# A change to a kernel

A Trainium2 kernel in raw Bass. Each change is traced through the code before it is run; then its result is given, and at the end why.

## The inputs

From the reference program:

~~~python
D_MODEL = 1024
BATCH = 1
SEQ = 256
DEPTH = 2
CTX_LEN = 256
GRID_W = 64
MLA_HEADS = 8
MLA_NOPE = 64
MLA_ROPE = 32
MLA_V = 64
MLA_QK = MLA_NOPE + MLA_ROPE
Q_LORA = 768
KV_LORA = 256
NA_HEADS = 8
NA_DIM = 64
NA_KH = 8
NA_KW = 16
D_FF = 4 * D_MODEL
N_BRANCH = 2
ROPE_BASE = 10000.0
ROPE_PAIRS = MLA_ROPE // 4
EPS = 1e-6
Q_BLOCK = 128
OFF_CQ = N_BRANCH * D_MODEL
OFF_CKV = OFF_CQ + Q_LORA
OFF_KR = OFF_CKV + KV_LORA
OFF_NA = OFF_KR + MLA_ROPE
IN_COLS = OFF_NA + 3 * NA_HEADS * NA_DIM
N_MEM = 256
GROUP_WIDTH = 512
D_MIX = 4 * GROUP_WIDTH
NORM_EPS = 1e-6
RET_HEADS = 4
RET_HEAD_DIM = 128
RET_CHUNK = 128
SSD_HEADS = 8
SSD_HEAD_DIM = 64
SSD_GROUPS = 2
SSD_STATE = 128
SSD_CONV = 4
SSD_CHUNK = 128
SSD_BC = SSD_GROUPS * SSD_STATE
SSD_CONV_DIM = GROUP_WIDTH + 2 * SSD_BC
SSD_NORM_GROUP = GROUP_WIDTH // SSD_GROUPS
DT_MIN = 1e-3
DT_MAX = 1e-1
A_INIT_MIN = 1.0
A_INIT_MAX = 16.0
SB_HEADS = 4
SB_HEAD_DIM = 128
SB_BLOCK = 128
MEM_HEADS = 4
MEM_HEAD_DIM = 128
def setup_inputs(seed=0):
    out = dict(first_inputs(seed))
    for name, value in second_inputs(seed + 1).items():
        if name != "x":
            out[name + "_2"] = value
    return out
def setup_inputs(seed=0):
    import zlib
    import numpy as np
    out = dict(_drawn_inputs(seed))
    spreads = {}
    factors = {'g_qa': 8.0,
     'g_mla_q': 8.0,
     'g_mla_k': 8.0,
     'g_na_q': 8.0,
     'g_na_k': 8.0,
     'rpb': 8.0,
     'pre_norm_g_2': 2.781,
     'post_norm_g_2': 4.782,
     'conv_b_2': 4.294,
     'd_skip_2': 200.0,
     'ssd_norm_g_2': 18.338,
     'mem_norm_g_2': 8.0}
    for name, (base, spread) in spreads.items():
        noise = np.random.default_rng([zlib.crc32(name.encode()), seed]).standard_normal(out[name].shape)
        drawn = base * np.exp(spread * noise) if base else spread * noise
        out[name] = jnp.asarray(drawn.astype(out[name].dtype))
    for name, factor in factors.items():
        out[name] = (out[name] * factor).astype(out[name].dtype)
    return out
~~~

## The kernel

This version passes the check below. Parts that the changes do not touch are left out, as marked.

~~~python
from contextlib import ExitStack
import numpy as np
import concourse.bass as bass
from concourse import mybir
F32 = mybir.dt.float32
ALU = mybir.AluOpType
ACT = mybir.ActivationFunctionType
AXX = mybir.AxisListType.X
P = 128
D, L, T, TC = 1024, 2, 256, 256
KT = D // P
TT = T + TC
QL, KVL, NH, NOPE, ROPE, VD = 768, 256, 8, 64, 32, 64
QK = NOPE + ROPE
ND = 64
FF = 4 * D
EPS = 1e-6
RING, SLOT = 5, 2048
BANKS = 8
W2 = 384
# ... lines 21 to 26 stand in the diff
GATES = [4, 5, 6, 7, 0, 1, 2, 3] + list(range(8, 16))
ADA = 24
FIRST = 8
COLUMN_CHUNKS, ROW_CHUNKS = (4, 5, 0, 1, 2), (6, 7, 3)
AFTER = {("cq", 4): 1, ("ckv", 0): 1, ("kr",): 1, ("nq", 1): 1, ("nq", 3): 1, ("nk", 1): 1, ("nk", 3): 1, ("uk", 3): 1,
         }
ROWS = 2 * FIRST + 8
GROUP = 3
GT = 8
NG = FF // P // GT
SPLIT = ("g1", "mo", "no", "g2", "out", "ff1", "ff2")
F32R = mybir.dt.float32r
RAW = 3
SMALL, SMALL_RAW, SMALL_HI = 1024, 6, 4
PLAIN2 = ("memk", "memv", "row", "uk", "uv")
SPLIT2 = ("cq", "ckv", "kr", "nq", "nk", "nv", "uq", "dt", "xbc", "rq", "rk", "sq", "sk", "mq", "rv", "sv", "gate", "out2")
PROJ2 = ([t for i in range(4) for t in (("xbc", 2 * i), ("sq", i), ("xbc", 2 * i + 1), (("rv", "sv")[i // 2], i % 2))]
         + [t for i in range(4) for t in (("rq", i), ("sk", i))] + [("dt",)]
         + [t for i in range(4) for t in (("rk", i), ("mq", i))])
C_CQ, C_CKV, C_KR, C_NA = 2 * D, 2 * D + QL, 2 * D + QL + KVL, 2 * D + QL + KVL + ROPE
(O_RQ, O_RK, O_RV, O_RG, O_XBC, O_Z, O_DT, O_SQ, O_SK, O_SV, O_SG, O_MQ, O_MG, _) = np.cumsum(
    [0, 512, 512, 512, 512, 1024, 512, 8, 512, 512, 512, 512, 512, 512]).tolist()
def weight_entries():
    out = []
    late = [2 * FIRST]
    def add(key, src, l, k0, nk, cols):
        out.append((key, src, l, k0, nk, cols))
        if l == 0 and src != "w_ada":
            for _ in range(AFTER.get((key[0], *key[2:]), 0)):
                j = late[0]
                late[0] += 1
                add(("row", 0, j), "w_ada", 0, 0, KT, range(P * j, P * j + P))
    def halves(key, src, l, nk, cols):
        for a in range(2):
            add((*key, a), src, l, P * (nk // 2) * a, nk // 2, cols)
    for l in range(L):
# ... lines 63 to 69 left out
        for i in range(2):
            add(("ckv", l, i), "w_in", l, 0, KT, range(C_CKV + P * i, C_CKV + P * i + P))
# ... lines 72 to 75 left out
        for i in range(NH // 2):
# ... lines 77 to 79 left out
        add(("uv", l), "w_ukv", l, 0, 2, [P * h + NOPE + e for h in range(NH) for e in range(VD)])
        for h in range(NH):
            add(("uq", l, h), "w_uq", l, 0, 6, range(QK * h, QK * h + QK))
# ... lines 83 to 101 left out
    starts = {"dt": O_DT, "xbc": O_XBC, "rq": O_RQ, "rk": O_RK, "sq": O_SQ, "sk": O_SK, "mq": O_MQ, "rv": O_RV, "sv": O_SV}
# ... lines 103 to 148 left out
def ring_slots(chunks):
    out, small, held, big, pairs = [], {}, [], {}, {}
    for i, (entries, _) in enumerate(chunks):
# ... lines 152 to 166 left out
        needed = i + (10 if entries[0][0] in (("xbc", 1, 0), ("sq", 1, 0)) else 9 if entries[0][0][0] in ("uk", "uv") else 0)
# ... lines 168 to 192 left out
def program(nc, dram, numbers):
    chunks, place = weight_chunks()
    ctx = ExitStack()
    with ctx:
# ... lines 197 to 210 left out
        def event(name, *key):
            assert not numbers or (name, *key) in numbers, (name, *key)
            return sem(name), numbers.get((name, *key), 1)
        def buffers(ring_name, items):
            rings[ring_name], freed[ring_name] = items, [None] * len(items)
        def take(eng, ring_name, key, until, among=None):
# ... lines 217 to 256 left out
        lowrank = sb("lowrank", [P, 4096])
# ... lines 258 to 311 left out
        ckv = lowrank[:, 3072:4096].rearrange("p (k t) -> p k t", k=2)
        bias = lowrank[:, :].rearrange("p (q h k) -> p q h k", q=2, h=NH)
        yg = lowrank[:, :].rearrange("p (k t) -> p k t", k=KT)
        mq = wide[:, 0:4096].rearrange("p (h t) -> p h t", h=NH)
        mk = wide[:, 4096:8192].rearrange("p (h t) -> p h t", h=NH)
# ... lines 317 to 325 left out
        mv = wide[:, 12288:14336].rearrange("p (t e) -> p t e", t=4)
        nv = wide[:, 14336:16384].rearrange("p (t e) -> p t e", t=4)
        heads1 = {"mq": mq, "mk": mk, "nq": nq, "nk": nk, "cq": cq, "ckv": ckv}
# ... lines 329 to 337 left out
        for name in ("rq", "rk", "sq", "sk", "mq", "memk"):
# ... lines 339 to 373 left out
        def tile_index(l, g, u):
            return 16 * [t[0] for t in groups(l)].index(g[0]) + u
# ... lines 376 to 386 left out
        def groups(l):
            mla = lambda hd: (hd, slice(0, QK))
            na = lambda hd: (hd // 2, slice(ND * (hd % 2), ND * (hd % 2) + ND))
            out = [("mla", mq, mk, mv, mla, TC, 4, 0)]
            if l == 0:
                out.append(("mlac", mq, mk, mv, mla, 0, 2, 0))
# ... lines 393 to 397 left out
        def _(pe):
            used = {"chunk": -1, "open": set()}
            def next_bank(*key, until, among=None):
                return take(pe, "bank", key, until, among)
            def weights(*key):
                i, off, nk, w = place[key]
                if i != used["chunk"]:
                    used["chunk"] = i
                    pe.wait_ge(*event(loaded(i), i))
                used["open"].add(i)
                slot = (small if slots[i][0] > 1 else ring)[:, slots[i][1], :]
                return slot[:, off:off + nk * w].rearrange("p (k w) -> p k w", k=nk)
# ... lines 410 to 432 left out
            def full(ins, *key, more=False):
                ins.then_inc(*signal("psum_full", *key))
                for i in used["open"]:
                    seen[("chunk_used", i)] = ("psum_full", *key)
                if not more:
                    used["open"] = set()
# ... lines 439 to 477 left out
            def head_sum(name, i, l, w):
                if name in ("nq", "nk"):
                    return sum_squares((name, i), l, 1, w, pair)
                ps = next_bank("ss", (name, i), l, until=("rs_log", (name, i), l))
                s = given("sq", ((name, i), l, 0))
                pe.wait_ge(*event("squared", (name, i), l, 0))
                mm = pe.matmul(ps[0:QK, 0:w], ones[0:QK, 0:QK], s[0:QK, 0:w], start=True, stop=True)
                full(mm, "ss", (name, i), l)
            def rotate(key, src, until):
                ps = next_bank(*key, until=until)
                mm = pe.matmul(ps[NOPE:QK, 0:T], c("rot")[NOPE:QK, :], src, start=True, stop=True)
                full(mm, *key)
            def nv_tile(l, i, t):
                ps = next_bank("nv", l, i, t, until=("v_copied", "nv", l, i, t))
# ... lines 492 to 499 left out
            def split_values(name, l, lw, i):
                banks = [next_bank(name, l, i, t, until=("v_copied", name, l, i, t)) for t in range(2)]
# ... lines 502 to 601 left out
            for l in range(L):
                t0 = q0(l)
                cw = TT - t0
# ... lines 605 to 609 left out
                for k in range(KT):
# ... lines 611 to 613 left out
                    last = [split_product(banks[i][:, 0:cw], group_w[i], k, h_hi1[:, k, t0:TT], h_lo1[:, k, t0:TT], KT)
# ... lines 615 to 617 left out
                    if l == 0 and k == 2:
                        turn_modulation(0, 2)
                for i in range(GROUP):
                    full(last[i], "cq", l, i, more=i < GROUP - 1)
                def project(name, i, c0):
                    ps = next_bank(name, l, i, until=(copied_by(name, l), name, l, i))
                    full(split_linear(ps[:, 0:TT - c0], (name, l, i), h_hi1[:, :, c0:TT], h_lo1[:, :, c0:TT], None),
                         name, l, i)
                def project_heads(name, c0, behind=None):
                    for i in range(5):
                        if i < 4:
                            project(name, i, c0)
                        if i == 0 and behind:
                            behind()
                        if i and not (behind and i == 4):
                            head_sum(name, i - 1, l, TT - c0)
                def project_keys(behind=None):
                    for k in range(KT):
                        pe.wait_ge(*event("h_lo", "n1", l, len(streams(l)) - KT + k))
                    project("ckv", 0, 0)
                    if behind:
                        behind()
                    project("ckv", 1, 0)
                    ps = next_bank("kr", l, 0, until=("copied", "kr", l, 0))
                    full(split_linear(ps[0:QK, :], ("kr", l), h_hi1, h_lo1, None), "kr", l, 0)
                for i in range(GROUP, 6):
                    project("cq", i, t0)
                if l == 0:
                    project_keys()
                    sum_squares("cq", l, 6, cw)
                    sum_squares("ckv", l, 2, TT)
                    project_heads("nq", t0)
                else:
                    project_heads("nq", t0, lambda: sum_squares("cq", l, 6, cw))
                    project_keys(lambda: head_sum("nq", 3, l, cw))
                    sum_squares("ckv", l, 2, TT)
# ... lines 654 to 668 stand in the diff
                for i in range(NH):
                    if i < NH:
                        ps = next_bank("mq", l, i, until=("copied", "mq", l, i))
                        w = split_weights(("uq", l, i))
                        for k in range(6):
                            if i == 0:
# ... lines 675 to 695 stand in the diff
                        hd, qt = head_tile(gname, u)
                        a, r = rows(hd)
                        q = qcol + P * qt
                        if gname[:3] == "mla":
                            pe.wait_ge(*event("roped", "mq", l, u // 2))
                            pe.wait_ge(*event("k_ready", l, u // 2))
                        else:
                            pe.wait_ge(*event("normed", ("nk", 3), l, 0))
                        return pe.matmul(ps[:, 0:P * nk], qs[r, a, q:q + P], ks[r, a, 0:P * nk], start=True, stop=True)
                    def value(ps, pair, turned, ks):
                        for i, t in [(0, t) for t in range(4)] + ([(1, t) for t in range(4)] if gname[0] == "n" else []):
                            pe.wait_ge(*event("v_copied", "mv" if gname[0] == "m" else "nv", l, i, t))
                        for k in ks:
                            for a in range(2):
                                v = VD * (2 * pair + a)
                                mm = pe.matmul(ps[VD * a:VD * a + VD, 0:T], vs[:, k, v:v + VD],
                                               turned[:, a, k, :], start=k == 0, stop=k == nk - 1)
                        return mm
                    return [((gname, l), u, nk, score, value) for u in range(2 * NH)]
                h_hi, h_lo = (h_parts[:, a, :, t0:TT] for a in range(2))
                gate_hi = h_hi1[:, :, t0:TT]
                b_hi, b_lo = (b_parts[:, a, :, t0:TT] for a in range(2))
                def turn_tile(name, n, hi, lo, by, ready=None):
                    ps = next_bank(name, l, n, until=(by, name, l, n))
                    full(split_linear(ps[:, 0:cw], (name, l, n), hi, lo, ready if n == 0 else None), name, l, n)
                gate_bank = [None]
                def gate_step(i):
                    n, step = divmod(i - FILL_FROM[l], FILL_STEPS[l])
                    if not 0 <= n < KT:
                        return
                    if step == 0:
                        gate_bank[0] = next_bank("g1", l, n, until=("gate_exp", "g1", l, n), among=GATE_BANKS)
                    w = split_weights(("g1", l, n))
                    at = KT // FILL_STEPS[l]
                    for k in range(at * step, at * step + at):
                        if n == 0:
                            pe.wait_ge(*event("h_lo", "h", l, k))
                        mm = split_product(gate_bank[0][:, 0:cw], w, k, gate_hi[:, k, :], h_lo[:, k, :], KT)
# ... lines 734 to 740 left out
                for n in range(KT if l else KT - 2):
                    ps = next_bank("out", l, n, until=("x_attn", l, n))
                    full(split_linear(ps[:, 0:cw], ("out", l, n), yg_hi[:, :, t0:TT], yg_lo[:, :, t0:TT],
                                      ("b_lo", "yg", l) if n == 0 else None), "out", l, n)
                if l:
                    sum_squares("n2", l, KT, cw)
                else:
                    closing_tiles("x_attn", "n2", l, yg_hi, yg_lo, "out", l)
                for g in range(NG):
                    if g == 0:
                        banks = [next_bank("ff1", l, n, until=("relu", l, n)) for n in range(2)]
                        weight = [split_weights(("ff1", l, n)) for n in range(2)]
                        if l:
                            for k in range(KT):
                                pe.wait_ge(*event("h_lo", "n2", l, k))
                                last = [split_product(banks[n][:, 0:cw], weight[n], k, h_hi[:, k, :], h_lo[:, k, :], KT)
# ... lines 757 to 767 left out
                    for n in range(GT * g + (0 if g else 2), GT * g + GT):
                        ps = next_bank("ff1", l, n, until=("relu", l, n))
                        full(split_linear(ps[:, 0:cw], ("ff1", l, n), h_hi, h_lo, None), "ff1", l, n)
                    closing = (l, g) == (0, NG - 1)
                    for n in range(KT - 2 if closing else KT):
                        ps = next_bank("ff2", l, g, n, until=("x_mlp", l, g, n))
                        full(split_linear(ps[:, 0:cw], ("ff2", l, g, n), b_hi, b_lo,
# ... lines 775 to 779 left out
            def memory_keys(l, i, where="memn_h"):
                ps = next_bank("memk", l, i, until=("copied2", "memk", l, i))
                full(linear(ps[:, 0:T], weights("memk", l - L, i), lambda k: memn[where][:, k, :], (where, l)), "memk", l, i)
            def memory_values(l, i, t):
                ps = next_bank("memv", l, i, t, until=("v_copied", "memv", l, i, t))
                for a in range(2):
                    w = weights("memv", l - L, i, a)
# ... lines 787 to 795 left out
            for lw in range(L):
# ... lines 797 to 804 left out
                freed_by = {"xbc": "copied", "rq": "roped", "rk": "roped", "sq": "copied2", "sk": "copied2", "mq": "copied2"}
# ... lines 806 to 831 left out
                for t in range(2):
                    ps = next_bank("xsT", l, t, until=("v_copied", "xs", l, 0, t))
# ... lines 834 to 849 left out
                for hd in range(8):
# ... lines 851 to 853 left out
                    for t in range(2):
                        pe.wait_ge(*event("v_copied", "xs", l, 0, t))
# ... lines 856 to 866 left out
                for hd in range(4):
# ... lines 868 to 873 left out
                    for t in range(2):
                        pe.wait_ge(*event("v_copied", "rv", l, hd // 2, t))
# ... lines 876 to 889 left out
                def sb_value(hd):
                    for t in range(2):
                        pe.wait_ge(*event("v_copied", "sv", l, hd // 2, t))
# ... lines 893 to 922 left out
                def mem_score(ps, u):
                    hd, qt = divmod(u, 2)
                    pe.wait_ge(*event("copied2", "mq", l, hd))
                    pe.wait_ge(*event("copied2", "memk", l, hd))
                    return pe.matmul(ps[:, 0:T], heads2["mq"][:, hd, P * qt:P * qt + P], heads2["memk"][:, hd, :],
                                     start=True, stop=True)
                def mem_value(ps, hd):
                    for k in range(2):
                        pe.wait_ge(*event("v_copied", "memv", l, hd // 2, k))
# ... lines 932 to 976 left out
                name = f"ada_in{j}" if j in COLUMN_CHUNKS else f"rows_in{j}"
                sp.dma_start(ada[:, j, :, :], dram["ada"][j]).then_inc(*signal(name, j, by=16))
            def first_x(a, after):
                sp.wait_ge(*event(f"{'ada' if after in COLUMN_CHUNKS else 'rows'}_in{after}", after))
                half = slice(KT // 2 * a, KT // 2 * a + KT // 2)
                sp.dma_start(x[:, half, :], dram["x"][:, half, :]).then_inc(*signal(f"x_in{a}", by=16))
            at = [0]
            def weight_chunk(i):
                size = chunks[i][1]
                kd, slot, old, _, _ = slots[i]
                for j in old:
                    if slots[j][0] == 1:
                        sp.wait_ge(*event("w_lo", j))
                    else:
                        sp.wait_ge(*event(*chunk_used(j)))
                to = small if kd > 1 else ring
                sp.dma_start(to[:, slot, 0:size], dram["w"][at[0]:at[0] + P * size].rearrange("(p s) -> p s", p=P)).then_inc(*signal(loaded(i), i, by=16))
                at[0] += P * size
            first_chunk(4)
            first_chunk(6)
            first_chunk(5)
            first_chunk(7)
            first_x(0, 4)
            first_chunk(3, 6)
            first_x(1, 5)
            first_chunk(0, 7)
            for i in range(GROUP):
                weight_chunk(i)
            first_chunk(1, 3)
            first_chunk(2, 0)
            for i in range(GROUP, len(chunks)):
                weight_chunk(i)
            sp.wait_ge(*event("x_out", 2 * L - 1, KT - 1))
            sp.dma_start(dram["out"], x2).then_inc(*signal("result_stored", by=16))
            sp.wait_ge(*event("result_stored"))
# ... lines 1012 to 1018 stand in the diff
                        pool.wait_ge(*event("psum_full", ("na", l), "T", 2 * NH - 1))
                    else:
                        pool.wait_ge(*event("row_used", 0, b - 2))
                    pool.dma_start(prob_all[:, 2 * (b % 2):2 * (b % 2) + 2, :].rearrange("p a t -> p (a t)"),
                                   dram["rows0"][b - ROWS]).then_inc(*signal(f"rows0_in{b % 2}", b, by=16))
                for j in range(ADA if l == 0 else 0):
                    if j == 0:
                        pool.wait_ge(*event("psum_full", "out", l, KT - 1, 1))
                    if j > 1:
                        pool.wait_ge(*event("row_used", 1, 2 * j - 3))
                    pool.dma_start(rows1[:, j % 2, :], dram["rows"][j]).then_inc(*signal(f"rows1_in{j % 2}", j, by=16))
            pool.wait_ge(*event("row_used", 1, 47))
            pool.dma_start(mem, dram["mem"]).then_inc(*signal("mem_in", by=16))
            pool.wait_ge(*event("psum_full", "out", L - 1, KT - 1))
            pool.dma_start(con2, dram["con2"]).then_inc(*signal("con2_in", by=16))
        @block.scalar
        def _(act):
            def rms(name, l, n, rows, w, used):
                r = take(act, "rs", (name, l), used)[0:rows, 0:w]
                act.wait_ge(*event("psum_full", "ss", name, l))
                act.activation(r, bank(("ss", name, l))[0:rows, 0:w], ACT.Ln, bias=eps[0:rows, :], scale=1.0 / n).then_inc(*signal("rs_log", name, l))
                act.wait_ge(*event("rs_log", name, l))
                act.activation(r, r, ACT.Exp, scale=-0.5).then_inc(*signal("rs", name, l))
            def square(name, l, k, n, src, rows=slice(0, P), kr=False):
                until = ("square_used", name, l, k) if k < n - 2 else ("psum_full", "ss", name, l)
                if (name, l, k) in (("n2", 0, KT - 3), ("n1", 1, KT - 3)):
                    until = (*until, 1)
                s = take(act, "sq", (name, l, k), until)
                if kr:
                    act.wait_ge(*event("kr_squared", l))
                    act.activation(s[NOPE:QK, :], krope[NOPE:QK, 1, :], ACT.Copy)
                act.activation(s[rows, 0:src.shape[-1]], src, ACT.Square).then_inc(*signal("squared", name, l, k))
            def half_square(name, l, k, a, done):
                s = take(act, "sq", (name, l, k), ("psum_full", "ss", name, l, 1)) if a == 0 else given("sq", (name, l, k))
                act.wait_ge(*event(*done, k, a))
                act.activation(s[:, cut[a]], x[:, k, cut[a]], ACT.Square).then_inc(*signal("squared", name, l, k, a))
# ... lines 1055 to 1070 left out
            def copy_values(name, l, i, t, dst, src_key):
                act.wait_ge(*event("psum_full", *src_key))
                act.activation(dst, bank(src_key)[:, 0:dst.shape[-1]], ACT.Copy).then_inc(*signal("v_copied", name, l, i, t))
# ... lines 1074 to 1143 left out
            for l in range(L):
                l_now[0] = l
                t0 = q0(l)
                cw = TT - t0
# ... lines 1148 to 1153 left out
                def norm2():
                    rms("n2", l, D, P, cw, ("scaled", "n2", l, KT - 1))
# ... lines 1156 to 1165 left out
                if l == 0:
# ... lines 1167 to 1177 left out
                    rms("n1", l, D, P, TT, ("scaled", "n1", l, KT - 1))
# ... lines 1179 to 1219 left out
                def head_rms(name, i, c0):
                    rms((name, i), l, ND, P, TT - c0, ("normed", (name, i), l, 0))
                def high_cq(k):
                    act.wait_ge(*event("normed", "cq", l, k))
                    act.activation(cq_hi[k][:, t0:TT], cq[:, k, t0:TT], ACT.Copy).then_inc(*signal("cq_hi", l, k))
                def projected_heads(name, c0, behind=None):
                    for i in range(5):
                        if name == "nk":
                            high_cq(i)
                        if i < 4:
                            projected(name, i, 1, c0)
                        if i == 0 and behind:
                            behind()
                        if i and not (behind and i == 4):
                            head_rms(name, i - 1, c0)
                def projected_keys(behind=None):
                    projected("ckv", 0, 2, 0)
                    if behind:
                        behind()
                    projected("ckv", 1, 2, 0)
                    split_weights(("kr", l), 3)
                    act.wait_ge(*event("copied", "kr", l, 0))
                    act.activation(krope[NOPE:QK, 1, :], krope[NOPE:QK, 0, :], ACT.Square).then_inc(*signal("kr_squared", l))
                for i in range(6):
                    projected("cq", i, 6, t0)
                    if l and i > 1:
                        high_h(KT + 2 * i - 4)
                        high_h(KT + 2 * i - 3)
                if l == 0:
                    projected_keys()
                    rms("cq", l, QL, P, cw, ("normed", "cq", l, 5))
                    rms("ckv", l, KVL, P, TT, ("normed", "ckv", l, 1))
                    projected_heads("nq", t0)
                else:
                    projected_heads("nq", t0, lambda: rms("cq", l, QL, P, cw, ("normed", "cq", l, 5)))
# ... lines 1255 to 1261 stand in the diff
                        high_cq(5)
                    if 5 < i < NH:
                        split_weights(("uq", l, i - 6), 1)
# ... lines 1265 to 1288 stand in the diff
                        split_half(i, a)
                    n, at = divmod(tile_index(l, g, u) - FILL_FROM[l], FILL_STEPS[l])
                    if at == 0 and n > 0:
                        gate_exp1(n - 1)
                def gate_exp1(n):
                    act.wait_ge(*event("psum_full", "g1", l, n))
                    act.activation(gate1(n)[:, t0:TT], bank(("g1", l, n))[:, 0:cw], ACT.Exp, scale=-1.0).then_inc(*signal("gate_exp", "g1", l, n))
                softmax([((g[0], l), u, P * g[6]) for g in groups(l) for u in range(2 * NH)], 4, split_gate, ("normed", ("mq", NH - 1), l, 0))
                for n in range(-(-(16 * len(groups(l)) - FILL_FROM[l]) // FILL_STEPS[l]) - 1, KT - 1):
                    gate_exp1(n)
                for k in range(KT):
                    if k == 4:
                        gate_exp1(KT - 1)
                    act.wait_ge(*event("y_copied", ("na", l), NH // 2 - 1))
                    act.activation(b_parts[:, 0, k, t0:TT], y_heads(k)[:, t0:TT], ACT.Copy).then_inc(*signal("b_hi", "y", l, k))
                def split_yg(n):
                    act.wait_ge(*event("yg", l, n))
                    act.activation(yg_hi[:, n, t0:TT], yg[:, n, t0:TT], ACT.Copy).then_inc(*signal("b_hi", "yg", l, n))
                for n in range(KT):
                    split_weights(("g2", l, n))
                    if n == 0:
                        act.wait_ge(*event("b_lo", "y", l, 3))
                    e = take(act, "tmp", ("g2", l, n), ("yg", l, n))
                    act.wait_ge(*event("psum_full", "g2", l, n))
                    act.activation(e[:, 0:cw], bank(("g2", l, n))[:, 0:cw], ACT.Exp, scale=-1.0).then_inc(*signal("gate_exp", "g2", l, n))
                    logistic(gate1(n)[:, t0:TT], "gate_one", "gate_sig", "g1", l, n)
                    logistic(e[:, 0:cw], "gate_one", "gate_sig", "g2", l, n)
                    if n:
                        split_yg(n - 1)
                split_yg(KT - 1)
                for n in range(KT if l else KT - 2):
                    split_weights(("out", l, n))
                    act.wait_ge(*event("x_attn", l, n))
                    square("n2", l, n, KT, x[:, n, t0:TT])
                if l:
                    norm2()
# ... lines 1325 to 1329 left out
                for g in range(NG):
# ... lines 1331 to 1343 left out
                    if (l, g) == (1, 0):
                        rms("mem", 2, D, P, T, ("mem_normed", KT - 1))
            def norm3(l):
# ... lines 1347 to 1354 left out
                rms("n3", l, D, P, T, ("h2", l, KT - 1))
# ... lines 1356 to 1363 left out
            def memory_values(l, i, t):
                copy_values("memv", l, i, t, vals2["memv"][:, t, 256 * i:256 * i + 256], ("memv", l, i, t))
# ... lines 1366 to 1369 left out
            for lw in range(L):
# ... lines 1371 to 1377 left out
                for name, *i in PROJ2:
# ... lines 1379 to 1394 left out
                    elif name in ("sq", "sk", "mq"):
                        act.wait_ge(*event("psum_full", name, l, i))
                        act.activation(heads2[name][:, i, :], bank((name, l, i))[:, 0:T], ACT.Copy,
                                           scale=float(P) ** -0.5 if name == "mq" else 1.0).then_inc(*signal("copied2", name, l, i))
                        if (name, i) == ("mq", 0):
# ... lines 1400 to 1403 left out
                    elif name in ("rv", "sv"):
                        for t in range(2):
                            copy_values(name, l, i, t, vals2[name][:, t, 256 * i:256 * i + 256], (name, l, i, t))
# ... lines 1407 to 1420 left out
                for t in range(2):
                    copy_values("xs", l, 0, t, vals2["xs"][:, t, :], ("xsT", l, t))
# ... lines 1423 to 1435 left out
                for hd in range(4):
                    gate_split(8 + hd)
                    gate_exp(8 + hd)
                    if hd == 0:
                        for g in range(2):
                            rms(("ssd", g), l, 256, P, T, ("gated", l, 5 + 2 * g))
# ... lines 1442 to 1466 left out
                for hd in range(4):
                    rms(("ret", hd), l, P, P, T, ("gated", l, hd))
# ... lines 1469 to 1504 left out
                rms("n4", l, D, P, T, ("x_out", l, KT - 1))
# ... lines 1506 to 1512 left out
        def _(dve):
# ... lines 1514 to 1529 left out
            def scale_norm(name, l, k, dst, gain, rows, w, slot, last=True):
                dve.wait_ge(*event("rs", *slot))
                dve.scalar_tensor_tensor(dst, dst, gain, given("rs", slot)[rows, 0:w], ALU.mult, ALU.mult).then_inc(*signal("normed", name, l, k))
# ... lines 1533 to 1603 left out
            for i, (name, n) in enumerate((("g_mla_q", QK), ("g_na_q", ND))):
# ... lines 1605 to 1659 left out
            for l in range(L):
                t0 = q0(l)
                cw = TT - t0
# ... lines 1663 to 1796 left out
                def projected_keys(behind=None):
                    projected("ckv", 0, 0)
                    if behind:
                        behind()
                    projected("ckv", 1, 0)
# ... lines 1802 to 1804 left out
                    dve.tensor_copy(krope[NOPE:QK, 0, :], bank(("kr", l, 0))[NOPE:QK, :]).then_inc(*signal("copied", "kr", l, 0))
                    dve.wait_ge(*event("copied", "kr", l, 0))
                    dve.tensor_scalar(krope[NOPE:QK, 2, :], krope[NOPE:QK, 0, :], p("g_mla_k", l)[NOPE:QK, :], None,
                                      ALU.mult).then_inc(*signal("kr_gain", l))
                    row_blocks(1)
                def scale_rank(name, n, c0, g):
                    for i in range(n):
                        scale_norm(name, l, i, heads1[name][:, i, c0:TT], p(g, l)[:, i:i + 1], slice(0, P), TT - c0, (name, l))
                def scale_cq():
                    dve.wait_ge(*event(copied_by("cq", l), "cq", l, 5))
                    scale_rank("cq", 6, t0, "g_qa")
                for i in range(6):
                    projected("cq", i, t0)
                    if l and i > 1:
                        scale_h(KT + 2 * i - 4)
                        scale_h(KT + 2 * i - 3)
                        low_h(KT + 2 * i - 4)
                    if i > 1:
                        add_square("cq", l, i - 1, cw)
                    if l and i > 1:
                        low_h(KT + 2 * i - 3)
                    if i in (3, 5):
                        row_blocks(1)
                if l == 0:
                    projected_keys()
                    scale_cq()
                    scale_rank("ckv", 2, 0, "g_kva")
                    projected_heads("nq", t0)
                else:
                    projected_heads("nq", t0, scale_cq)
                    projected_keys(lambda: scale_head("nq", 3, t0))
                    scale_rank("ckv", 2, 0, "g_kva")
                projected_heads("nk", 0)
                kr = krope[NOPE:QK, 2, TC:TT]
                e = krope[NOPE:QK, 0, 0:T]
                dve.wait_ge(*event("psum_full", "krot", l))
                dve.wait_ge(*event("kr_squared", l))
                dve.tensor_tensor(e, bank(("krot", l))[NOPE:QK, 0:T], c("sin")[NOPE:QK, :], ALU.mult).then_inc(*signal("krot_sin", l))
# ... lines 1843 to 1849 stand in the diff
                        low_cq(5)
                    if 5 < i < NH:
                        split_weights(("uq", l, i - 6), 1)
                    if i < NH:
# ... lines 1854 to 1861 stand in the diff
                                                 r[0:NOPE, :], ALU.mult, ALU.mult)
                        dve.tensor_tensor(mk[NOPE:QK, v, :], krope[NOPE:QK, 2, :], r[NOPE:QK, :], ALU.mult).then_inc(*signal("k_ready", l, v))
                def scale_query(v):
                    scale_norm(("mq", v), l, 0, mq[0:QK, v, t0:TT], gq[0:QK, l:l + 1], slice(0, QK), cw, (("mq", v), l))
                def rope_query(v):
                    e = (krope[:, 0, :] if v < NH - 2 else tmp_all[:, 3, :])[NOPE:QK, T * (v % 2):T * (v % 2) + T]
                    q = mq[NOPE:QK, v, TC:TT]
                    dve.wait_ge(*event("psum_full", "qrot", l, v))
                    dve.tensor_tensor(e, bank(("qrot", l, v))[NOPE:QK, 0:T], c("sin")[NOPE:QK, :], ALU.mult).then_inc(*signal("q_sin", l, v))
                    then(dve.tensor_tensor(q, q, c("cos")[NOPE:QK, :], ALU.mult))
                    dve.wait_ge(*event("q_sin", l, v))
                    dve.tensor_tensor(q, q, e, ALU.add).then_inc(*signal("roped", "mq", l, v))
                for i in range(NH):
                    if i < NH - 2:
                        split_weights(("uq", l, i + 2), 1)
                    if i < NH:
                        copy("mq", l, i, mq[0:QK, i, t0:TT], slice(0, QK))
                    if i:
                        scale_query(i - 1)
                    if i > 1:
                        rope_query(i - 2)
                place_y = {g[0]: (g[5], g[7]) for g in groups(l)}
                def y_out(g, pair):
                    qcol, y0 = place_y[g[0]]
# ... lines 1886 to 1893 stand in the diff
                        dve.wait_ge(*event("psum_full", ("mla" if l else "mlac", l), "S", 2 * NH - 1))
                    each = 4 if l else 2
                    for k in range(each * (i - first), each * (i - first) + each):
                        if 0 <= k < KT:
                            dve.tensor_copy(h_parts[:, 1, k, t0:TT], h_lo1[:, k, t0:TT]).then_inc(*signal("h_lo", "h", l, k))
                    if g[0] == "mla" and u in (11, 13):
                        split_half(place["g1", l, 0][0], u // 2 - 5)
                    for j, a in split_turn(l, i - 1):
                        split_half(j, a)
                softmax([((g[0], l), u, P * g[6]) for g in groups(l) for u in range(2 * NH)], 4, y_out, with_tile)
                if l:
                    split_weights(("g2", l, 0), 1)
                for k in range(KT):
                    dve.wait_ge(*event("b_hi", "y", l, k))
                    ins = dve.tensor_tensor(b_parts[:, 1, k, t0:TT], y_heads(k)[:, t0:TT],
                                            b_parts[:, 0, k, t0:TT].bitcast(F32), ALU.subtract)
                    ins.then_inc(*(signal("b_lo", "y", l, k) if k < 4 else signal("b_lo", "y4", l, k - 4)))
                def low_yg(n):
                    dve.wait_ge(*event("b_hi", "yg", l, n))
                    dve.tensor_tensor(yg_lo[:, n, t0:TT], yg[:, n, t0:TT], yg_hi[:, n, t0:TT].bitcast(F32),
                                      ALU.subtract).then_inc(*signal("b_lo", "yg", l, n))
                def merge(name, other, n):
                    e = gate1(n)[:, t0:TT] if name == "g1" else given("tmp", (name, l, n))[:, 0:cw]
                    dve.wait_ge(*event("psum_full", other, l, n))
                    dve.wait_ge(*event("gate_sig", name, l, n))
                    dve.tensor_tensor(e, e, bank((other, l, n))[:, 0:cw], ALU.mult).then_inc(*signal("merged", other, l, n))
                    if name == "g2":
                        dve.wait_ge(*event("merged", "no", l, n))
                        dve.tensor_tensor(yg[:, n, t0:TT], gate1(n)[:, t0:TT], e, ALU.add).then_inc(*signal("yg", l, n))
                for n in range(KT):
                    split_weights(("g2", l, n))
                    one_plus(gate1(n)[:, t0:TT], "gate_exp", "gate_one", "g1", l, n)
                    if n:
                        merge("g2", "no", n - 1)
                    one_plus(given("tmp", ("g2", l, n))[:, 0:cw], "gate_exp", "gate_one", "g2", l, n)
                    row_blocks(1)
# ... lines 1930 to 1945 left out
                for n in range(KT if l else KT - 2):
                    split_weights(("out", l, n))
                    residual(n, 16, "x_attn", "out", l, n)
                    if n > 1:
                        add_square("n2", l, n - 1, cw)
# ... lines 1951 to 1993 left out
                for g in range(NG):
                    for n in range(GT * g, GT * g + GT + 1):
                        if n < GT * g + GT:
# ... lines 1997 to 1999 left out
                            dve.tensor_scalar(r, bank(("ff1", l, n))[:, 0:cw], 0.0, None, ALU.max).then_inc(*signal("relu", l, n))
# ... lines 2001 to 2261 left out
def lay_out(a):
# ... lines 2263 to 2307 left out
    bias = np.ascontiguousarray(bias.reshape(L, NH, 2, P, T).transpose(0, 3, 2, 1, 4)).astype(np.float32)
# ... lines 2309 to 2317 left out
def constants():
# ... lines 2319 to 2329 left out
    put(con, CONST, "rot", rot, slice(NOPE, QK))
# ... lines 2331 to 2337 left out
    put(con, CONST, "cos", np.cos(ang), slice(NOPE, QK))
    put(con, CONST, "sin", np.sin(ang), slice(NOPE, QK))
# ... lines 2340 to 2370 left out
~~~

## The check

Each version is built for the chip and then run in the instruction-level simulator with its race detector on. The run must end, and the outputs must be finite and agree with the reference within bounds. A version can fail by a data race, a semaphore race, a deadlock, NaN or inf, wrong values, a read of memory that it has not written, or a refusal by the build. The simulator fills memory that was never written with NaN and refuses most reads of bytes that still belong to an earlier tile.

## Change 1, to the kernel above

~~~diff
--- before.py
+++ after.py
@@ -21,6 +21,7 @@
 GRID, KW, KH = 64, 16, 8
 NEG = -1e30
 AHEAD = 3
+VALUES_AT = (2, 4, 7)
 LINE = 128
 TURN_BANKS, VALUE_BANKS, GATE_BANKS = (0, 1, 2, 3, 4), (5,), (6, 7)
 FILL_FROM, FILL_STEPS = (34, 18), (4, 2)
@@ -654,15 +655,21 @@
                 project_heads("nk", 0)
                 pe.wait_ge(*event("kr_gain", l))
                 rotate(("krot", l), krope[NOPE:QK, 2, TC:TT], ("krot_sin", l))
-                for i in range(NH + 1):
+                for i in range(NH + 2):
                     if i < NH and i % 2 == 0:
                         ps = next_bank("mk", l, i // 2, until=("copied", "mk", l, i + 1))
                         mm = linear(ps[:, :], weights("uk", l, i // 2), lambda k: ckv[:, k, :], ("normed", "ckv", l))
                         full(mm, "mk", l, i // 2)
-                    if i:
-                        head_sum("mk", i - 1, l, TT)
+                    if i > 1:
+                        head_sum("mk", i - 2, l, TT)
                     if i < NH:
                         nv_tile(l, i // 4, i % 4)
+                def latent_values(t):
+                    w = weights("uv", l)
+                    ps = next_bank("mv", l, 0, t, until=("v_copied", "mv", l, 0, t))
+                    for k in range(2):
+                        mm = pe.matmul(ps[:, :], ckv[:, k, P * t:P * t + P], w[:, k, :], start=k == 0, stop=k == 1)
+                    full(mm, "mv", l, 0, t)
                 def turn_query(i):
                     pe.wait_ge(*event("normed", ("mq", i), l, 0))
                     rotate(("qrot", l, i), mq[NOPE:QK, i, TC:TT], ("q_sin", l, i))
@@ -675,21 +682,19 @@
                                 pe.wait_ge(*event("cq_lo", l, k))
                             mm = split_product(ps[0:QK, 0:cw], w, k, cq_hi[k][:, t0:TT], cq_lo[:, k, t0:TT], 6)
                         full(mm, "mq", l, i)
-                    if i < 4:
-                        w = weights("uv", l)
-                        ps = next_bank("mv", l, 0, i, until=("v_copied", "mv", l, 0, i))
-                        for k in range(2):
-                            mm = pe.matmul(ps[:, :], ckv[:, k, P * i:P * i + P], w[:, k, :], start=k == 0, stop=k == 1)
-                        full(mm, "mv", l, 0, i)
                     if i:
                         head_sum("mq", i - 1, l, cw)
                     if i > 1:
                         turn_query(i - 2)
+                    if i in VALUES_AT:
+                        latent_values(VALUES_AT.index(i))
+                head_sum("mq", NH - 1, l, cw)
                 def last_queries(u):
                     if u == 0:
+                        latent_values(3)
+                    if u == 1:
                         turn_query(NH - 2)
-                        head_sum("mq", NH - 1, l, cw)
-                    if u == 2:
+                    if u == 4:
                         turn_query(NH - 1)
                 def head_tiles(gname, qs, ks, vs, rows, qcol, nk):
                     def score(ps, u):
@@ -1012,7 +1017,7 @@
         @block.gpsimd
         def _(pool):
             for l in range(L):
-                pool.wait_ge(*event("psum_full", "mq", l, NH - 1))
+                pool.wait_ge(*event("psum_full", "mv", l, 0, 3))
                 pool.dma_start(bias[:, :, :, :], dram["bias"][l]).then_inc(*signal("bias_in", l, by=16))
                 for b in range(ROWS, 48 if l == 0 else 0):
                     if b < ROWS + 2:
@@ -1255,7 +1260,7 @@
                     projected_keys(lambda: head_rms("nq", 3, t0))
                     rms("ckv", l, KVL, P, TT, ("normed", "ckv", l, 1))
                 projected_heads("nk", 0)
-                for i in range(NH + 1):
+                for i in range(NH + 2):
                     if i in (0, 2, 3):
                         split_weights(("nv", l, i // 2, i != 2), 1)
                     if i == 0:
@@ -1265,24 +1270,27 @@
                     if i < NH:
                         act.wait_ge(*event("copied", "mk", l, i))
                         square(("mk", i), l, 0, 1, mk[0:NOPE, i, :], slice(0, NOPE), kr=i < 4)
-                    if i:
-                        rms(("mk", i - 1), l, QK, QK, TT, ("k_ready", l, i - 1))
+                    if i > 1:
+                        rms(("mk", i - 2), l, QK, QK, TT, ("k_ready", l, i - 2))
                     if i < NH:
                         j, t = divmod(i, 4)
                         copy_values("nv", l, j, t, nv[:, t, 256 * j:256 * j + 256], ("nv", l, j, t))
+                def latent_values(t):
+                    copy_values("mv", l, 0, t, mv[:, t, :], ("mv", l, 0, t))
                 for i in range(NH):
                     if i < NH - 2:
                         split_weights(("uq", l, i + 2), 1)
                     if i < NH:
                         act.wait_ge(*event("copied", "mq", l, i))
                         square(("mq", i), l, 0, 1, mq[0:QK, i, t0:TT], slice(0, QK))
-                    if i < 4:
-                        copy_values("mv", l, 0, i, mv[:, i, :], ("mv", l, 0, i))
                     if i:
                         rms(("mq", i - 1), l, QK, QK, cw, ("normed", ("mq", i - 1), l, 0))
+                    if i in VALUES_AT:
+                        latent_values(VALUES_AT.index(i))
+                rms(("mq", NH - 1), l, QK, QK, cw, ("normed", ("mq", NH - 1), l, 0))
                 def split_gate(g, u):
                     if g[0] == "mla" and u == 0:
-                        rms(("mq", NH - 1), l, QK, QK, cw, ("normed", ("mq", NH - 1), l, 0))
+                        latent_values(3)
                     if g[0] == "mla" and u in (4, 8):
                         split_half(place["g1", l, 0][0], u // 4 - 1)
                     for i, a in split_turn(l, tile_index(l, g, u)):
@@ -1843,7 +1851,7 @@
                 then(dve.tensor_tensor(kr, kr, c("cos")[NOPE:QK, :], ALU.mult))
                 dve.wait_ge(*event("krot_sin", l))
                 then(dve.tensor_tensor(kr, kr, e, ALU.add))
-                for i in range(NH + 1):
+                for i in range(NH + 2):
                     if i in (0, 2, 3):
                         split_weights(("nv", l, i // 2, i != 2), 1)
                     if i == 0:
@@ -1854,8 +1862,8 @@
                         r = slice(NOPE * (i % 2), NOPE * (i % 2) + NOPE)
                         dve.wait_ge(*event("psum_full", "mk", l, i // 2))
                         dve.tensor_copy(mk[0:NOPE, i, :], bank(("mk", l, i // 2))[r, :]).then_inc(*signal("copied", "mk", l, i))
-                    if i:
-                        v = i - 1
+                    if i > 1:
+                        v = i - 2
                         dve.wait_ge(*event("rs", ("mk", v), l))
                         r = given("rs", (("mk", v), l))
                         dve.scalar_tensor_tensor(mk[0:NOPE, v, :], mk[0:NOPE, v, :], p("g_mla_k", l)[0:NOPE, :],
@@ -1886,8 +1894,12 @@
                     dve.wait_ge(*event("psum_full", g, "Y", pair))
                     dve.tensor_copy(y_heads(y0 + pair)[:, qcol:qcol + T], bank((g, "Y", pair))[:, 0:T]).then_inc(*signal("y_copied", g, pair))
                 def with_tile(g, u):
-                    if g[0] == "mla" and u < 3:
-                        (lambda: rope_query(NH - 2), lambda: scale_query(NH - 1), lambda: rope_query(NH - 1))[u]()
+                    if (g[0], u) == ("mla", 1):
+                        rope_query(NH - 2)
+                    if (g[0], u) == ("mla", 2):
+                        scale_query(NH - 1)
+                    if (g[0], u) == ("mla", 4):
+                        rope_query(NH - 1)
                     i = tile_index(l, g, u)
                     first = 16 if l else 32
                     if i == first:
~~~

### Trace

1. The hunks, in order.
 - Constants: `VALUES_AT = (2, 4, 7)` is added.
 - PE, mk loop: `NH + 2` trips; `head_sum("mk", i - 2)` runs one trip later than before. Touches banks "mk", "ss", "nv" and the pool "sq".
 - PE: new `latent_values(t)`, writing bank ("mv", l, 0, t) from `ckv` and the weights "uv".
 - PE, query loop: the mv products move from i = 0..3 to i = 2, 4, 7; the last `head_sum("mq", 7)` follows the loop; mv tile 3 goes to u = 0, turn_query(6) to u = 1, turn_query(7) to u = 4.
 - Pool: the wait before the bias DMA becomes `psum_full mv 0 3`.
 - ACT: the mk loop and the mv copies move in the same way; rms of ("mq", 7) precedes `split_gate`, and mv copy 3 runs at u = 0.
 - DVE: the mk loop lags by two; `with_tile` does rope 6 at u = 1, scale 7 at u = 2, rope 7 at u = 4.

2. The mk loop on PE. Trip 0: mk0 bank, nv tile 0. Trip 1: nv tile 1. Trip 2: mk1 bank, head_sum 0, nv tile 2. Trip 8: head_sum 6. Trip 9: head_sum 7. All eight heads are summed. `i < NH` guards the mk and nv parts, so trips 8 and 9 index nothing out of range.

3. The mk loop on ACT. Trip 0: square 0, nv copy 0. Trip 1: square 1, nv copy 1. Trip 2: square 2, rms 0. Before, square 1 preceded rms 0; now squares 0, 1 and 2 precede it. Does square 2 need a slot that only a later head_sum frees? `square` takes "sq" with until ("psum_full", "ss", name, l), and head_sum 0 is issued by PE in its trip 2 after the mk1 product. That head_sum waits for `squared` 0, not for rms. mk1's bank waits for whoever had it earlier. PE does not need square 2 for head_sum 0, so even with two "sq" slots square 2 waits only for head_sum 0, which needs square 0. No cycle there.

4. DVE, same loop. Trip 2 copies mk head 2 (needs mk1, issued in PE trip 2) and then waits for `rs` of head 0. That rs needs head_sum 0, which PE issues after mk1 and after `squared` 0. ACT reaches rms 0 after square 2, which waits for `copied mk 2`, done by DVE before it waits for rs 0. The chain runs forward. The krope copy: `kr=i < 4` writes row slice NOPE:QK of the sq slot for the first four heads only. Is the slot for later heads still valid there? Head i reads all 96 rows of its slot, so rows 64:96 must survive in that slot from a head four earlier. That fits four rotating "sq" slots; `take` rotation is by the order of takes, which stays 0..7 on ACT. Nothing else takes "sq" between mk squares, so the rotation is the same.

5. Does the lag make mk bank or "rs" use wrong? `rms` takes "rs" until ("k_ready", l, v), still signalled by DVE in order 0..7. Between, the takes on ACT are only rms. DVE multiplies with given("rs"). The order is unchanged, so the slots' releases are unchanged.

6. The event numbers. `event` asserts `(name, *key) in numbers` when numbers is set; the keys of `mv`, `mk` and `mq` events all still have producers: psum_full mv 0..3, v_copied mv 0..3, and roped mq 0..7. The counts come from the program rather than constants as far as is printed.

7. PE, query loop. i = 0: mq0. i = 1: mq1, head_sum 0. i = 2: mq2, head_sum 1, turn_query 0, mv tile 0. i = 4: mv 1. i = 7: mq7, head_sum 6, turn_query 5, mv 2; then head_sum 7. At u = 0 mv 3, u = 1 turn_query 6, u = 4 turn_query 7. All rotations 0..7 and all mv tiles 0..3 are issued.

8. Chunk use by `weights("uv", l)`. `weights` does: `if i != used["chunk"]: used["chunk"] = i; pe.wait_ge(*event(loaded(i), i))`, and `full` records `seen[("chunk_used", i)]` as the latest psum_full for that chunk. Before, the last read of uv was at i = 3; now it is at u = 0, after all of uq 0..7. Which ring slot does uv's chunk hold, and can a later chunk that PE needs first be queued behind it? SP loads in order in `weight_chunk`, waiting `chunk_used(j)` for each j in `old`, or `w_lo` where `slots[j][0] == 1`. If a chunk of uq 7 reuses uv's slot, SP waits for mv 3, which PE issues after uq 7: a deadlock.

9. Test that against the ring. "uv" is in `PLAIN2`, and the printed line `needed = i + (10 if ... else 9 if entries[0][0][0] in ("uk", "uv") else 0)` gives the uk and uv chunks a hold of nine chunks past their own index. After uv come uq 0..7, eight chunks if each has its own (6·96 = 576 columns; `SMALL` is 1024, so two do not fit one small slot). The ninth is then the one after uq 7. A hold to i + 9 is what lets uv be read after uq 7, since index i + 8 is uq 7. What `needed` does with the slot is in left-out lines, but this constant is unchanged and covers i + 8. In layer 0 `AFTER` adds row chunks after ("uk", 3), which lies before uv, so none falls among uv and uq. The suspicion closes as far as printed lines go.

10. The `bias` DMA. `bias = lowrank[:, :]` spans all 4096 columns, which includes `ckv = lowrank[:, 3072:4096]` and presumably cq at 0:3072. The old wait on psum_full mq 7 covered mv 3 as it came earlier on PE. Now mv 3 is the last reader of ckv. The new wait is on `psum_full mv 0 3`, whose matmul is later on PE than mq 7; the Trainium skill states that MATMULs start and complete in program order, so it covers mq 7 also. Among the other readers of lowrank, ACT high_cq and DVE low_cq precede the mq products by their events. Closed by the replaced wait line.

11. When is bias first needed? DVE or PE adds it in the "na" tiles, after "mla". In layer 1 the groups are mla and na; the DMA start moves from mq7 to shortly after, still before. The Pool wait has no PE dependency back, so no cycle.

12. The softmax prologue. `softmax(..., 4, split_gate, ("normed", ("mq", NH - 1), l, 0))` on ACT passes a key and waits for normed mq 7. DVE signals it at with_tile u = 2 (`scale_query(NH - 1)`), as before at u = 1→2: before, the lambdas were rope 6, scale 7, rope 7 at u = 0, 1, 2; now 1, 2, 4. If ACT takes a first slot only after normed mq 7, DVE must reach u = 2 without it. The key is the last argument, and its use is left out; in `rms` the same key is the until of the "rs" slot, so it is likely the releaser of an "rs" buffer shared by softmax.

13. Where does rms ("mq", 7) sit? Now before the softmax on ACT, needing head_sum 7, which PE issues after the loop, before tiles. `square` 7 precedes it in trip 7. Fine.

14. DVE at u = 1 waits for `psum_full qrot 6`, issued by PE in last_queries(1). It needs `normed mq 6`: DVE's loop gives `scale_query(i - 1)` up to 6 at i = 7. Met. PE at u = 4 waits for normed mq 7 from DVE u = 2. With `AHEAD = 3`, PE may run three tiles ahead: PE at u = 4 is then beside DVE tile 1 or 2. DVE tile 2 needs PE's score 2, issued before PE u = 4. Closed: the move from 2 to 4 loosens it.

15. Scores need roped heads. `score` waits `roped mq u // 2`. Score 12 needs roped 6 (DVE u = 1); score 14 needs roped 7 (DVE u = 4). PE at 14 leads DVE by a few. Closed.

16. Values: `value` waits `v_copied mv 0 t` for t 0..3; ACT copies mv 3 in split_gate u = 0, after PE's last_queries(0). PE's first value follows several scores. The bank of mv 3: `next_bank` without `among` at the softmax stage, when score banks use `TURN_BANKS`. Its release is ACT's copy at u = 0. If a score needs that bank before, PE waits for ACT's u = 0, and ACT's u = 0 needs score 0 at most, which PE issues about there. The old code took `ss` mq 7 similarly at u = 0, released by ACT at u = 0.

17. `rope_query`'s scratch: for v = 6, 7 it is `tmp_all[:, 3, :]`. "tmp" in ACT: g2 takes come after the softmax. rope 7 now ends at u = 4 rather than 2; tile_index-driven split and gate fills start at FILL_FROM 18 or 34, and the fourth tmp slot's other users at tiles before are in left-out lines.

18. Weighing. Certain faults: none found. The riskiest new access is mv 3's late read of ckv against the bias DMA, closed by `pool.wait_ge(*event("psum_full", "mv", l, 0, 3))`; next is the uv chunk's hold, covered by `needed` at + 9. The unseen bodies of softmax and the ring leave some doubt. The forecast is a pass.

Verdict before the run: it passes the check (chance of passing: 70 in 100).

### Result

The version passed the check. It also gave the right result on a Trainium2 chip.

## Why change 1 passed

A near version failed with a data race:

~~~text
RaceCondition: Single-core race (core 0)
WRITE(lowrank) without proper synchronization with prior op READ(lowrank) which is PE instruction #851, but this WRITE is only synchronized with PE instructions through #848. The current op is SDMA packets on SWDGE queue 0 (qPoolDynamic) engines 0,1,2,3,4,5,6,7,8,9,10,11,12,13,14,15 (#0 on engine 0).
Prior Instruction I-1135 :  PE Matmult wait:S[rs_log]>=24 out=[dt.float32@bank6_set:[[512, 128], [1, 512]]] in=[dt.float32@ring_set+1024:[[10240, 128], [1, 512]], dt.float32@lowrank_set+3328:[[4096, 128], [1, 128]]] start_tensor_calc=True stop_tensor_calc=False tile_size=(128, 128) tile_position=(0, 0) 
[cut]
~~~

From that version to this one:

~~~diff
--- before.py
+++ after.py
@@ -1018,5 +1018,5 @@
         def _(pool):
             for l in range(L):
-                pool.wait_ge(*event("psum_full", "mq", l, NH - 1))
+                pool.wait_ge(*event("psum_full", "mv", l, 0, 3))
                 pool.dma_start(bias[:, :, :, :], dram["bias"][l]).then_inc(*signal("bias_in", l, by=16))
                 for b in range(ROWS, 48 if l == 0 else 0):
@@ -1288,7 +1288,7 @@
                     if i in VALUES_AT:
                         latent_values(VALUES_AT.index(i))
+                rms(("mq", NH - 1), l, QK, QK, cw, ("normed", ("mq", NH - 1), l, 0))
                 def split_gate(g, u):
                     if g[0] == "mla" and u == 0:
-                        rms(("mq", NH - 1), l, QK, QK, cw, ("normed", ("mq", NH - 1), l, 0))
                         latent_values(3)
                     if g[0] == "mla" and u in (4, 8):
~~~

The place most easily broken is `ckv = lowrank[:, 3072:4096]`, which `bias = lowrank[:, :]` overlays. Value tile 3 now reads `ckv` at u = 0, after all the query products, so the bias DMA must wait for that tile. `pool.wait_ge(*event("psum_full", "mv", l, 0, 3))` does so: the signal is attached to that tile's last matmul, and the Trainium skill (TensorE page) says matmuls start and complete in program order, so earlier mv and mq reads are covered too.

The near version kept `event("psum_full", "mq", l, NH - 1)`. Its message names a PE matmul reading `lowrank_set+3328`, with operand `[1, 128]`. 3328 = 3072 + 256, which is k = 0, columns 256:384 of `ckv`: by the code that is `P * t` with t = 2, the tile issued at i = 7 after the mq 7 product. The write is synchronized with PE only through #848, and the read is #851. It is an SDMA write on `qPoolDynamic`; the message does not name its DMA, but the bias DMA is a Pool DMA whose destination is a view of `lowrank`, and its wait is the Pool line that differs. In the kernel before the change, mv stood at i = 0..3, ahead of mq 7, so the old wait protected it.

The other differing line moves `rms` of the last query ahead of the softmax; no run shows it alone.

The trace in hindsight. The decisive step is 10, which found the overlay and the replaced wait; the near run confirms it.
Step 12 says "before, the lambdas were rope 6, scale 7, rope 7 at u = 0, 1, 2; now 1, 2, 4", which is right, but "as before at u = 1→2" blurs it: scale 7 moved from u = 1 to u = 2.
Steps 9, 12, 14 (what `AHEAD` does), 16 and 17 rest on left-out bodies of the ring, softmax and slot code; the pass settles those doubts for the simulator's schedule, and a chip run also gave the right result. Step 4's four "sq" slots are inferred, not printed.

To carry over. When a reader of a buffer is moved later on its engine, find every DMA that overwrites an alias of that buffer and check that its wait covers the new last reader.
